# A change to a kernel

A Trainium2 kernel in raw Bass. Each change is traced through the code before it is run; then its result is given, and at the end why.

## The inputs

From the reference program:

~~~python
D_MODEL = 1024
BATCH = 1
SEQ = 512
DEPTH = 1
CTX_LEN = 256
GRID_W = 64
D_MIX = D_MODEL
HEAD_DIM = 64
ATT_HEADS = 8
ATT_KV_HEADS = 2
GQA_GROUP = ATT_HEADS // ATT_KV_HEADS
D_ATT = ATT_HEADS * HEAD_DIM
D_ATT_KV = ATT_KV_HEADS * HEAD_DIM
ATT_SCALE = HEAD_DIM ** -0.5
ROPE_THETA = 10000.0
ROPE_PAIRS = HEAD_DIM // 4
Q_BLOCK = 128
RWKV_HEADS = 8
RWKV_HEAD = 64
D_RWKV = RWKV_HEADS * RWKV_HEAD
D_DECAY_LORA = 64
D_AAA_LORA = 64
D_GATE_LORA = 128
D_RWKV_IN = 3 * D_RWKV + D_DECAY_LORA + D_AAA_LORA + D_GATE_LORA
D_IN = D_ATT + 2 * D_ATT_KV + D_RWKV_IN
ATT_CUTS = (D_ATT, D_ATT + D_ATT_KV, D_ATT + 2 * D_ATT_KV)
RWKV_CUTS = (D_RWKV, 2 * D_RWKV, 3 * D_RWKV, 3 * D_RWKV + D_DECAY_LORA,
             3 * D_RWKV + D_DECAY_LORA + D_AAA_LORA)
N_EXPERTS = 16
CAPACITY_FACTOR = 2
D_EXPERT = D_MODEL
N_MOD = 6
LN_EPS = 1e-5
RMS_EPS = 1e-6
GN_EPS = 64e-5
L2_EPS = 1e-12
ALPHA = (2.0 * DEPTH) ** 0.25
BETA = (8.0 * DEPTH) ** -0.25
DEPTH_2 = 2
N_HEADS_DIL = 6
def setup_inputs(seed=0):
    out = dict(first_inputs(seed))
    for name, value in second_inputs(seed + 1).items():
        if name != "x":
            out[name + "_2"] = value
    return out
def setup_inputs(seed=0):
    import zlib
    import numpy as np
    out = dict(_drawn_inputs(seed))
    spreads = {}
    factors = {'q_gain': 8.0,
     'k_gain': 8.0,
     'decay_up': 8.0,
     'lnx_g': 4.031,
     'lnx_b': 8.0,
     'diff_subln_gain_2': 4.851}
    for name, (base, spread) in spreads.items():
        noise = np.random.default_rng([zlib.crc32(name.encode()), seed]).standard_normal(out[name].shape)
        drawn = base * np.exp(spread * noise) if base else spread * noise
        out[name] = __import__('jax').numpy.asarray(drawn.astype(out[name].dtype))
    for name, factor in factors.items():
        out[name] = (out[name] * factor).astype(out[name].dtype)
    return out
~~~

## The kernel

This version passes the check below. Parts that the changes do not touch are left out, as marked.

~~~python
from contextlib import ExitStack
import math
import numpy as np
# ... lines 4 to 9 stand in the diff
P = 128
D = 1024
KD = D // P
T, TC = 512, 256
NT, NTC = T // P, TC // P
NTA = NT + NTC
NALL = T + TC
HD = 64
NH, NKV = 8, 2
NE, CAP = 16, 64
NRW = 14
FF = 2816
NF = FF // P
# ... lines 23 to 25 left out
SLOT = 4096
RING = 4
NEG = -1.0e30
def constants():
    t = np.arange(P)
    ident = np.eye(P, dtype=np.float32)
    cum = np.zeros((2, P, 258), np.float32)
# ... lines 33 to 35 left out
    first = (s <= mid) * 1.0
    cum[0, :, 0:128] = (s <= q) * 1.0 - first
# ... lines 38 to 60 left out
    before = np.zeros((P, NT, T), np.float32)
# ... lines 62 to 66 left out
    mult = np.zeros(rel.shape)
# ... lines 68 to 76 left out
    return {"k_ident": ident, "k_cum": cum, "k_gram": gram, "k_lev": lev, "k_ones2": ones2,
            "k_hsel": hsel, "k_rope": rope, "k_before": before, "k_slots": slots,
            "k_bias": np.ascontiguousarray(bias), "k_sb": np.ascontiguousarray(sb)}
class Marks:
    def __init__(self, known, final):
        self.known, self.now, self.final, self.sems = known, {}, final, {}
    def past(self, *key):
        lane, n = self.known.get(key, ("pe", 0))
        assert not self.final or key in self.known, key
        return self.sems[lane], n
class Lane:
    def __init__(self, name, engine, sem, marks):
        self.name, self.engine, self.sem, self.marks = name, engine, sem, marks
        self.wait_ge = engine.wait_ge
        self.n = 0
    def did(self, ins, *key):
        self.n += 1
        if key:
            self.marks.now[key] = (self.name, self.n)
    def name_last(self, *key):
        self.marks.now[key] = (self.name, self.n)
    def own(self):
        return self.sem, self.n
def build(nc, a, out, known, final, upto, debug):
    ctx = ExitStack()
    marks = Marks(known, final)
    with ctx:
# ... lines 104 to 120 stand in the diff
            def take(self, *shape):
                r = region(self.at, *shape)
                self.at += int(np.prod(shape))
                assert self.at <= self.end, ("arena", self.at, self.end)
                return r
            def branch(self):
                return Stack(self.at, self.end)
        lanes = {}
        for name, eng in (("pe", nc.tensor), ("act", nc.scalar), ("dve", nc.vector), ("pool", nc.gpsimd),
                          ("sp", nc.sync)):
# ... lines 131 to 134 left out
        ring_full = [sem(f"ring_full{i}") for i in range(RING)]
# ... lines 136 to 138 left out
        past = marks.past
        V, S, TE, G = nc.vector, nc.scalar, nc.tensor, nc.gpsimd
        views = {"final_x": None}
        def program(l_):
            me = l_
            n_loads, smalls, stages = [0], {}, []
            slot_fills = [0] * RING
            keep = Stack(RING * SLOT)
            def stream_many(parts):
                n = n_loads[0]
                n_loads[0] += 1
                at, views_ = (n % RING) * SLOT, []
                if me.name == "sp" and n >= RING:
                    me.wait_ge(*past("freed", n - RING))
                for shape, src in parts:
                    views_.append(region(at, *shape))
                    at += int(np.prod(shape))
                    if me.name == "sp":
                        me.engine.dma_start(views_[-1], src).then_inc(ring_full[n % RING], 16)
                slot_fills[n % RING] += 16 * len(parts)
                return (n, slot_fills[n % RING]), views_
            def stream(src, shape):
                n, v = stream_many([(shape, src)])
                return n, v[0]
            def hold_stream(after):
                if me.name == "sp":
                    for e in ("pe", "act", "dve", "pool"):
                        me.wait_ge(*past("end", after, e))
            def small(key, pairs, after=None):
                smalls[key] = (small_in[len(smalls)], 16 * len(pairs))
                if me.name == "sp":
                    if after:
                        for e in ("pe", "act", "dve", "pool"):
                            me.wait_ge(*past("end", after, e))
                    for dst, src in pairs:
                        me.engine.dma_start(dst, src).then_inc(smalls[key][0], 16)
            def stage(name, **fns):
                if me.name == "sp":
                    stages.append(name)
                    return
                fn = fns.get(me.name)
                if fn is not None:
                    if stages:
                        for other in ("pe", "act", "dve", "pool"):
                            me.wait_ge(*past("end", stages[-1], other))
# ... lines 184 to 190 stand in the diff
                            l.wait_ge(*past(name, "read", i - 8))
                        for n in g.get("loads", ()):
                            l.wait_ge(ring_full[n[0] % RING], n[1])
                        for k in g.get("have", ()):
# ... lines 195 to 200 stand in the diff
                            if m[0] == "t":
                                ins = TE.transpose(m[1](bank), m[2], m[3])
                            else:
                                ins = TE.matmul(m[1](bank), m[2], m[3], start=m[4], stop=m[5])
# ... lines 205 to 215 stand in the diff
                            if g["by"] == who:
                                l.wait_ge(*past(name, "made", i))
                                g["read"](l, banks[:, i % 8, :])
                                l.name_last(name, "read", i)
                        extra = act_extra if who == "act" else dve_extra
                        if extra:
                            extra(l)
                    return f
                stage(name, pe=f_pe, act=reader("act"), dve=reader("dve"), pool=pool_fn)
            def copy_out(dst, view=lambda b: b):
                def read(l, bank):
                    if l is act:
                        l.did(S.activation(dst, view(bank), ACT.Copy).then_inc(l.sem, 1))
                    else:
                        l.did(V.tensor_copy(dst, view(bank)).then_inc(l.sem, 1))
                return read
            def acc(view, pairs):
                n = len(pairs)
                return [("m", view, x, y, i == 0, i == n - 1) for i, (x, y) in enumerate(pairs)]
            def halves(i):
# ... lines 236 to 241 stand in the diff
            gt2 = keep.take(D)
            modcol = keep.take(48, 2)
            stats = keep.take(256)
            base = keep.branch()
            m = base.branch()
            c16, sil, sg16 = m.take(P), m.take(16), m.take(16)
            modrow, brow = m.take(6 * D), m.take(6 * D)
            small("mod", [(c16[0:8, :], a["c"].rearrange("o (k p) -> (o k) p", p=P)),
                          (c16[8:16, :], a["c_ctx"].rearrange("(k p) -> k p", p=P)),
                          (brow[0:1, :], a["b_ada"]), (brow[1:2, :], a["b_ada"])])
            def silu_c_read(l, bank):
                l.did(S.activation(sg16, bank[:, 0:16], ACT.Sigmoid).then_inc(l.sem, 1), "silu_c")
            def silu_c(l):
                l.wait_ge(*past("silu_c"))
                l.did(V.tensor_tensor(sil, banks[:, 0, 0:16], sg16, ALU.mult).then_inc(l.sem, 1))
            def fill_ones(l):
                l.did(G.memset(ones, 1.0).then_inc(l.sem, 1))
            products("c_T", [{"have": ("mod", "const"), "by": "act", "read": silu_c_read,
                              "mms": [("t", lambda b: b[:, 0:16], c16[0:16, :], ident[0:16, 0:16])]}],
                     dve_extra=silu_c, pool_fn=fill_ones)
            silv = sil.rearrange("p (v k) -> p k v", k=KD)
            w_ada = a["w_ada"][0].rearrange("(k p) n -> p k n", p=P)
            groups = []
            for n in range(12):
                ln, w = stream(w_ada[:, :, n * 512:(n + 1) * 512], (KD, 512))
                cs = slice(n * 512, (n + 1) * 512)
                def read(l, bank, cs=cs):
                    l.did(V.tensor_tensor(modrow[0:2, cs], bank[0:2, :], brow[0:2, cs], ALU.add).then_inc(l.sem, 1))
# ... lines 270 to 277 left out
            groups = [{"by": "dve", "read": modcol_read,
# ... lines 279 to 285 left out
            def norm_stage(name, src, dst, tiles, need, affine=None, into=None):
# ... lines 287 to 290 left out
                def f_dve(l):
# ... lines 292 to 304 left out
                    for i in range(tiles):
                        l.did(V.tensor_scalar(dst(i), src(i), mv[:, i, 0:1], rs[:, i:i + 1], ALU.subtract, ALU.mult).then_inc(l.sem, 1))
# ... lines 307 to 320 left out
            def transpose_groups(src, dst_of, n_tiles, tile0, nk, col=None, width=P):
                gs = []
                for k in range(nk):
                    def read(l, bank, k=k):
                        v = bank[:, 0:n_tiles * P]
                        if col is None:
                            if l is act:
                                l.did(S.activation(dst_of(k), v, ACT.Copy).then_inc(l.sem, 1))
# ... lines 329 to 341 left out
            hT = m.take(KD, NALL)
# ... lines 343 to 353 left out
            hT = m.take(KD, NALL)
# ... lines 355 to 379 left out
            products("cols", [{"have": ("cols",), "by": "dve", "read": cols_read,
                               "mms": [("t", lambda b: b[:, 0:34], rows[0:34, :], ident[0:34, 0:34])]}],
                     pool_fn=pad_zero)
            w_in = a["w_in"][0].rearrange("(k p) n -> p k n", p=P)
            ws = [stream(w_in[:, :, s * 512:(s + 1) * 512], (KD, 512)) for s in range(5)]
            groups = []
# ... lines 386 to 395 left out
            for j in range(NRW):
# ... lines 397 to 399 left out
                for t0, t1, o in ((0, T, 1), (T, NALL, 3)):
                    def read(l, bank, j=j, t0=t0, t1=t1, o=o):
                        if j >= 2 and t0 == 0:
                            l.wait_ge(*past("shifted", j - 2))
                        l.did(S.activation(pb[:, j % 2, t0 + o:t1 + o], bank[:, 0:t1 - t0], ACT.Copy).then_inc(l.sem, 1),
# ... lines 405 to 422 left out
            def attention(name, heads, width, score, val, dst, scale, bufs, bias=None, lam=None, need=()):
                units = [(i, h, t) for i, h in enumerate(heads) for t in range(NT)]
# ... lines 425 to 444 left out
                def f_pe(l):
                    for k in need:
                        l.wait_ge(*smalls[k])
                    def turn(u):
                        i, h, t = units[u]
                        l.wait_ge(*past(name, "P", u))
                        for g in range((n_key[t] + 3) // 4):
                            b, c = tb_of[u, g]
                            if c >= 3:
                                l.wait_ge(*past(name, "T", *by_cnt[c - 3]))
                            for j in range(4 * g, min(4 * g + 4, n_key[t])):
                                ins = TE.transpose(banks[:, b, (j - 4 * g) * P:(j - 4 * g + 1) * P],
                                                   sb(u)[:, j * P:(j + 1) * P], ident)
                            l.did(ins.then_inc(l.sem, 1), name, "turned", u, g)
                        if t == NT - 1:
                            if i >= 1:
                                l.wait_ge(*past(name, "out", i - 1))
                            for g in range((n_key[t] + 3) // 4):
                                l.wait_ge(*past(name, "T", u, g))
                            po = HD * (h % 2)
                            for j in range(n_key[t]):
                                q0 = 0 if full else j * P
                                ins = TE.matmul(banks[po:po + HD, 7, q0:T], val(h, j), pt[:, i % 2, j, q0:T],
                                                start=(j == 0), stop=(j == n_key[t] - 1))
                            l.did(ins.then_inc(l.sem, 1), name, "pv", i)
                    ahead = 3 if nset == 1 and not full else 2
                    for u in range(len(units) + lag):
                        if u < len(units):
                            i, h, t = units[u]
                            if u >= ahead:
                                l.wait_ge(*past(name, "E", u - ahead))
                            for s, pieces in enumerate(score(h, t)):
                                w = width(t)
                                for q, k, c, n in pieces:
                                    ins = TE.matmul(sc_view(u, s, w)[:, c:c + n], q, k, start=True, stop=True)
                            l.did(ins.then_inc(l.sem, 1), name, "S", u)
                        if u >= lag:
                            turn(u - lag)
                def f_dve(l):
# ... lines 484 to 497 left out
                                                         op0=ALU.mult, op1=ALU.add).then_inc(l.sem, 1), name, "P", u)
                        else:
                            l.did(V.tensor_scalar(p1, p1, c[:, 4:5], None, ALU.mult).then_inc(l.sem, 1), name, "P", u)
                    for u in range(len(units) + 1):
                        if u < len(units):
# ... lines 503 to 506 left out
                            if u >= 3:
                                l.wait_ge(*past(name, "turned", u - 3, (n_key[units[u - 3][2]] + 3) // 4 - 1))
# ... lines 509 to 522 left out
                def f_act(l):
                    def evac(u):
                        i, h, t = units[u]
                        for g in range((n_key[t] + 3) // 4):
# ... lines 527 to 529 left out
                            m_ = min(4, n_key[t] - 4 * g)
                            l.did(S.activation(pt[:, i % 2, 4 * g:4 * g + m_, t * P:(t + 1) * P],
                                               banks[:, tb_of[u, g][0], 0:m_ * P].rearrange("p (a b) -> p a b", b=P),
                                               ACT.Copy).then_inc(l.sem, 1), name, "T", u, g)
                        if t == NT - 1:
                            l.wait_ge(*past(name, "pv", i))
                            po = HD * (h % 2)
                            l.did(S.activation(dst(h), banks[po:po + HD, 7, :], ACT.Copy).then_inc(l.sem, 1), name, "out", i)
# ... lines 538 to 552 left out
            def part_two():
# ... lines 554 to 573 left out
                def qk_dve(l):
# ... lines 575 to 600 left out
                    for t in range(NT):
# ... lines 602 to 604 left out
                        cs = tab[:, 0].unsqueeze(1).to_broadcast([P, 10, 2, 16])
# ... lines 606 to 650 left out
            def part_three():
# ... lines 652 to 671 left out
                XT = high.take(CELLS, 2, 256)
# ... lines 673 to 743 left out
                def step(n):
# ... lines 745 to 846 left out
                    def lev_pe(l):
                        def second(i, q):
# ... lines 849 to 853 left out
                            for h in range(2):
# ... lines 855 to 857 left out
                                if i < 6:
                                    ins = TE.matmul(b[:, h * 256 + P:h * 256 + 256], p1, tt, start=True, stop=True)
                            l.did(ins.then_inc(l.sem, 1), lv, "XTmade", i, q)
                        for i in range(1, 7):
                            for q in range(CELLS):
# ... lines 863 to 869 left out
                                for h in range(2):
                                    ins = TE.matmul(b[:, h * P:(h + 1) * P], Al(q)[:, h * P:(h + 1) * P], XT[:, q, h, 0:P],
# ... lines 872 to 877 left out
                    def lev_act(l):
                        for i in range(1, 7):
                            for q in range(CELLS):
# ... lines 881 to 883 left out
                                l.did(S.activation(P1(q), banks[:, ((i - 1) * CELLS + q) % 4, 0:256], ACT.Copy).then_inc(l.sem, 1), lv, "P1", i, q)
# ... lines 885 to 894 left out
                    def seq_pe(l):
                        for d in range(2):
                            if n:
                                l.wait_ge(*past(sq_, "state", d))
                            for q in range(4 * d, 4 * d + 4):
# ... lines 900 to 902 left out
                                for h in range(2):
                                    ins = TE.matmul(banks[:, d, hd(q, h)], Gm[:, q, h, 256:384], vtm[:, order[d][n], hd(q, h)],
                                                    start=(n == 0), stop=(n == 0 or h == 1))
                            l.did(ins.then_inc(l.sem, 1), sq_, "Wmade", d)
                        for d in range(2):
                            l.wait_ge(*past(sq_, "W", d))
                            for q in range(4 * d, 4 * d + 4):
                                for h in range(2):
                                    ins = TE.matmul(banks[:, 2 + d, hd(q, h)], XT[:, q, h, 0:P], wu[:, 0, d, hd(q, h)],
                                                    start=True, stop=True)
                            l.did(ins.then_inc(l.sem, 1), sq_, "Umade", d)
                        for d in range(2):
                            l.wait_ge(*past(sq_, "U", d))
                            c = order[d][n]
                            if n < NTA - 1:
                                for q in range(4 * d, 4 * d + 4):
                                    js = slice((q % 4) * P, (q % 4 + 1) * P)
                                    TE.matmul(banks[:, 4 + d, js], BKt[:, q, 0, :], wu[:, 1, d, js], start=True, stop=False)
                                    ins = TE.matmul(banks[:, 4 + d, js], BKt[:, q, 1, :], vtm[:, c, js], start=False, stop=True)
                                l.did(ins.then_inc(l.sem, 1), sq_, "Smade", d)
                            if c < NT:
                                for q in range(4 * d, 4 * d + 4):
                                    TE.matmul(banks[:, 6 + d, (q % 4) * P:(q % 4 + 1) * P], RA[:, q, P:256], state[:, d, q % 4, :],
                                              start=True, stop=False)
                                    for h in range(2):
                                        TE.matmul(banks[:, 6 + d, hd(q, h)], Gm[:, q, h, 128:256], wu[:, 1, d, hd(q, h)],
                                                  start=False, stop=False)
                                        ins = TE.matmul(banks[:, 6 + d, hd(q, h)], Gm[:, q, h, 384:512], vtm[:, c, hd(q, h)],
                                                        start=False, stop=(h == 1))
                                l.did(ins.then_inc(l.sem, 1), sq_, "Ymade", d)
                    def seq_act(l):
                        for d in range(2):
                            l.wait_ge(*past(sq_, "Wmade", d))
                            l.did(S.activation(wu[:, 0, d, :], banks[:, d, :], ACT.Copy).then_inc(l.sem, 1), sq_, "W", d)
                        for d in range(2):
                            l.wait_ge(*past(sq_, "Umade", d))
                            l.did(S.activation(wu[:, 1, d, :], banks[:, 2 + d, :], ACT.Copy).then_inc(l.sem, 1), sq_, "U", d)
                    def seq_dve(l):
# ... lines 941 to 950 left out
                        for d in range(2):
# ... lines 952 to 964 left out
                            if c < NT:
                                l.wait_ge(*past(sq_, "Ymade", d))
                                first = order[1 - d].index(c) > n
                                if first:
                                    l.did(V.tensor_copy(ytm[:, c, :], banks[:, 6 + d, :]).then_inc(l.sem, 1))
                                else:
                                    l.did(V.tensor_tensor(ytm[:, c, :], banks[:, 6 + d, :], ytm[:, c, :], ALU.add).then_inc(l.sem, 1))
# ... lines 972 to 989 left out
                small("lnx", [(lg, a["lnx_g"].to_broadcast([P, 512])), (lb, a["lnx_b"].to_broadcast([P, 512]))],
                      after="rwkv5seq")
# ... lines 992 to 994 left out
                def gn_dve(l):
# ... lines 996 to 1000 left out
                    l.did(V.tensor_tensor(y3, y3, bc(mu8), ALU.subtract).then_inc(l.sem, 1))
# ... lines 1002 to 1026 left out
            def part_four():
                x1 = region(base.at, NT, D)
                xin_at, gt_at, y_at, hid_at = (base.at + n * D for n in (4, 12, 16, 24))
# ... lines 1030 to 1032 left out
                small("ln1", [(xr, a["x"][0].rearrange("(t p) n -> p t n", p=P)),
                              (g1, a["ln1_g"].to_broadcast([P, D])), (b1, a["ln1_b"].to_broadcast([P, D]))],
                      after="rwkv5seq")
# ... lines 1036 to 1069 left out
                before = sm.take(P)
# ... lines 1071 to 1074 left out
                def logits_read(l, bank):
# ... lines 1076 to 1078 left out
                    l.did(V.tensor_tensor(aff, lg, mx4.unsqueeze(2).to_broadcast([P, NT, NE]), ALU.subtract).then_inc(l.sem, 1), "router_in")
# ... lines 1080 to 1089 left out
                products("router", [{"have": ("router",), "by": "dve", "read": logits_read, "mms": [
# ... lines 1091 to 1093 left out
                    act_extra=router_act, dve_extra=router_dve)
# ... lines 1095 to 1102 left out
                def ranks(l):
                    l.engine.wait_ge(scratch_io, 32)
                    for t in range(NT):
                        for e in range(NE):
                            s_ = aff[:, t, e:e + 1]
# ... lines 1108 to 1162 left out
                hid = hb.take(2, D)
                sgt = hb.take(2, 512)
                hidT = hb.take(2, KD, P)
# ... lines 1166 to 1173 left out
                def gate_up(q):
                    for hf in range(2):
                        v = slice(hf * 512, hf * 512 + 512)
                        for kind in ("gate", "up"):
# ... lines 1178 to 1180 left out
                            if kind == "gate":
                                def first(l, bank, q=q, hf=hf):
                                    if 2 * q + hf >= 2:
                                        l.wait_ge(*past(ex_, "gated", 2 * q + hf - 2))
                                    l.did(S.activation(sgt[:, hf, :], bank, ACT.Sigmoid).then_inc(l.sem, 1), ex_, "sig", q, hf)
                                def read(l, bank, q=q, hf=hf, v=v):
                                    l.wait_ge(*past(ex_, "sig", q, hf))
                                    if q >= 2:
                                        l.wait_ge(*past(ex_, "turned", q - 2))
                                    l.did(V.tensor_tensor(hid[:, q % 2, v], bank, sgt[:, hf, :], ALU.mult).then_inc(l.sem, 1), ex_, "gated", 2 * q + hf)
                                g["first"] = ("act", first)
                            else:
                                def read(l, bank, q=q, hf=hf, v=v):
                                    l.wait_ge(*l.own())
                                    l.did(V.tensor_tensor(hid[:, q % 2, v], bank, hid[:, q % 2, v], ALU.mult).then_inc(l.sem, 1), ex_, "hid", q, hf)
                            g["read"] = read
                            gs.append(g)
                def down(q):
                    for hf in range(2):
# ... lines 1200 to 1202 left out
                        def read(l, bank, q=q, hf=hf):
                            if q >= 2:
                                l.wait_ge(*past(ex_, "downed", q - 2))
                            l.did(S.activation(hidT[:, q % 2, 4 * hf:4 * hf + 4, :], bank.rearrange("p (a b) -> p a b", b=P),
                                               ACT.Copy).then_inc(l.sem, 1), ex_, "hidT", q, hf)
# ... lines 1208 to 1210 left out
                        gs.append(g)
                    for hf in range(2):
                        v = slice(hf * 512, hf * 512 + 512)
                        w = pair_weights("down", q, hf)
                        g = {"by": halves(hf), "loads": [w[0][0], w[1][0]], "after": [(ex_, "hidT", q, 0), (ex_, "hidT", q, 1)],
                             "mms": two(w, lambda k, e, q=q: hidT[:, q % 2, k, 64 * e:64 * e + 64]),
                             "read": copy_out(ysb[:, q, v])}
                        if hf == 1:
                            g["name"] = (ex_, "downed", q)
                        gs.append(g)
                for q in range(NE // 2 + 1):
                    if q < NE // 2:
                        gate_up(q)
                    if q:
                        down(q - 1)
                products(ex_, gs)
                small("ln2", [(region(xin_at, D), a["ln2_g"].to_broadcast([P, D])),
                              (region(xin_at + D, D), a["ln2_b"].to_broadcast([P, D]))], after="experts")
                tmpx2 = region(xin_at + 2 * D, 2, 512)
                residual("scatter", None, gt2, x1, x1,
                         lambda q, t, hf: (GgT[:, q, t * P:(t + 1) * P], ysb[:, q, hf * 512:(hf + 1) * 512]), NE // 2, tmpx2, hv="ln2")
                norm_stage("norm_x2", lambda i: x1[:, i, :], lambda i: x1[:, i, :], NT, [],
                           affine=(region(xin_at, D), region(xin_at + D, D)))
# ... lines 1234 to 1240 stand in the diff
                ones2 = rest.take(P)
                sbk = rest.take(3, P)
                lamp = rest.take(2, 4, 32)
                lam = rest.take(8)
                st = rest.take(3, 8)
                ss = rest.take(16)
                grows = region(base.at + 4 * D, P)
                gains = a["norm_gains_2"]
                small("second", [(grows[0:96, :], gains.rearrange("l n (k p) -> (l n k) p", p=P)),
                                 (grows[96:98, 0:64], a["diff_subln_gain_2"]), (grows[96:98, 64:128], a["diff_subln_gain_2"]),
                                 (ones2, a["k_ones2"]), (sbk, a["k_sb"]),
                                 (lamp, a["diff_lambda_2"].rearrange("l a n -> (l a n)").unsqueeze(0).to_broadcast([P, 256]))],
                      after="norm_x2")
                lam_init = [0.8 - 0.6 * math.exp(-0.3 * l) for l in range(2)]
                def lam_dve(l):
# ... lines 1256 to 1261 left out
                    l.did(V.tensor_tensor(lam[:, 4:6], lv[:, :, 1], lv[:, :, 0], ALU.subtract).then_inc(l.sem, 1))
# ... lines 1263 to 1271 left out
                def between(name, coef, row, col, key=None):
                    ybank = lambda t: banks[:, 2 * t:2 * t + 2, :].rearrange("p a b -> p (a b)")
                    scr = region(rest_end, 2, D)
                    def f_act(l):
# ... lines 1276 to 1292 left out
                        for t in range(NT):
                            for hf in (1,):
                                l.wait_ge(*past(name, "turned", t, hf))
                                for i in range(4):
                                    k = 4 * hf + i
                                    if True:
                                        l.did(S.activation(hT[:, k, t * P:(t + 1) * P], banks[:, 2 * t + hf, i * P:(i + 1) * P],
                                                           ACT.Copy, scale=col(k)).then_inc(l.sem, 1))
# ... lines 1301 to 1333 left out
                    def evac(l, t):
                        for hf in (0,):
                            l.wait_ge(*past(name, "turned", t, hf))
                            for i in range(4):
                                k = 4 * hf + i
                                if True:
                                    l.did(V.tensor_scalar(hT[:, k, t * P:(t + 1) * P], banks[:, 2 * t + hf, i * P:(i + 1) * P],
                                                          col(k), None, ALU.mult).then_inc(l.sem, 1))
                    def f_pe(l):
                        if col is None:
                            return
                        for t in range(NT):
                            l.wait_ge(*past(name, "xs", t))
                            for hf in range(2):
                                for i in range(4):
                                    k = 4 * hf + i
# ... lines 1350 to 1355 stand in the diff
                body = rest.at
# ... lines 1357 to 1403 stand in the diff
                    qk = m5.take(16, T)
                    y_at_ = rest_end - 2 * D
                    odd_a = [region(y_at_ + 3 * 512, T), grow[:, 0:T], grow[:, T:2 * T]]
                    qz_a = lambda h: qk[:, h // 2, :] if h % 2 == 0 else odd_a[h // 2]
                    vt = m5.take(NT, D)
                    extra = m5.at
                    w_src = a["w_in_2"][l_].rearrange("(k p) n -> p k n", p=P)
                    ws = [stream(w_src[:, :, s_ * 512:(s_ + 1) * 512], (KD, 512)) for s_ in range(6)]
                    fm = {c * P: i for i, c in enumerate([0, 1, 2, 3, 4, 5, 9, 10, 11, 12, 15, 16, 17, 18, 19, 20])}
                    tm = {768: (256, 0), 1024: (128, 256), 1664: (256, 384), 2688: (384, 640)}
                    gs = []
                    for c0 in sorted(list(fm) + list(tm)):
                        n, w = ws[c0 // 512]
                        o = c0 % 512
                        if c0 in fm:
                            i = fm[c0]
                            def read(l, bank, i=i):
                                if 10 <= i < 13:
                                    if l is act:
                                        l.did(S.activation(qk[:, i, :], bank, ACT.Copy, scale=HD ** -0.5).then_inc(l.sem, 1))
                                    else:
                                        l.did(V.tensor_scalar(qk[:, i, :], bank, HD ** -0.5, None, ALU.mult).then_inc(l.sem, 1))
                                elif i < 3:
                                    for h in range(2):
                                        hs = slice(64 * h, 64 * h + 64)
# ... lines 1429 to 1458 left out
                    def pad_b_pool(l):
                        l.did(G.memset(region(body, 6 * T), 0.0).then_inc(l.sem, 1))
# ... lines 1461 to 1497 left out
                    products(nm + "sub", [{"by": "dve", "read": (lambda l, b, i=i: sub_read(l, b, i)),
                                           "mms": acc(lambda b: b, [(ones2, sq2[:, i, :])])} for i in range(2)],
                             act_extra=sub_act, dve_extra=sub_dve)
# ... lines 1501 to 1514 left out
                    def st_pe(l):
                        def zs(i, b0, start_only):
                            for s_ in (0, 1, 3, 2):
                                b, c, _ = where[s_]
                                n = T - s_ * P
                                ins = TE.matmul(banks[:, b0 + b, c:c + n], qk[:, 13 + i // 2, s_ * P:(s_ + 1) * P],
                                                qz_c(i)[:, s_ * P:T], start=True, stop=start_only)
                                if not start_only:
                                    for j in range(s_, NT):
                                        m_ = T - j * P
                                        oj = where[j][2]
                                        ins = TE.matmul(banks[:, b0 + b, c + (j - s_) * P:c + n], sbk[:, 0 if j == s_ else 1, :],
                                                        sp[:, i % 2, oj:oj + m_], start=False, stop=(j == NT - 1))
                            return ins
                        for i in range(6 + 2):
# ... lines 1530 to 1533 left out
                            if i >= 2:
# ... lines 1535 to 1539 left out
                                for j in range(NT):
                                    oj = where[j][2]
                                    ins = TE.matmul(banks[po:po + HD, 6 + h % 2, j * P:T], vt[:, j, 640 + h * HD:640 + (h + 1) * HD],
                                                    wt[:, h % 2, oj:oj + T - j * P], start=(j == 0), stop=(j == NT - 1))
                                l.did(ins.then_inc(l.sem, 1), nb, "pv", h)
# ... lines 1545 to 1572 left out
                    def out_copy(l, h):
                        po = half(h)
                        l.did(S.activation(mixT[po:po + HD, 5 + h // 2, :], banks[po:po + HD, 6 + h % 2, :], ACT.Copy).then_inc(l.sem, 1), nb, "o", h)
# ... lines 1576 to 1607 left out
                    def out_pe(l):
                        for hf, (n, w) in enumerate(wos):
                            l.wait_ge(ring_full[n[0] % RING], n[1])
                            for t in range(NT):
                                for k in range(KD):
                                    ins = TE.matmul(banks[:, 2 * t + hf, :], mixT[:, k, t * P:(t + 1) * P], w[:, k, :],
                                                    start=(k == 0), stop=(k == KD - 1))
                            l.did(ins.then_inc(l.sem, 1), nm, "out", hf)
# ... lines 1616 to 1637 left out
            if me.name == "sp":
# ... lines 1639 to 1643 left out
                for name in debug or ():
                    v = views[name]
                    shape = [v.shape[i] for i in range(len(v.shape))]
                    sends.append((nc.dram_tensor("dbg_" + name, shape, F32, kind="ExternalOutput").ap(), v))
# ... lines 1648 to 1652 left out
        def _(eng):
            program(lanes["sp"])
        @block.tensor
        def _(eng):
            program(pe)
        @block.scalar
        def _(eng):
            program(act)
        @block.vector
        def _(eng):
            program(dve)
        @block.gpsimd
        def _(eng):
# ... lines 1666 to 1692 left out
~~~

## The check

Each version is built for the chip and then run in the instruction-level simulator with its race detector on. The run must end, and the outputs must be finite and agree with the reference within bounds. A version can fail by a data race, a semaphore race, a deadlock, NaN or inf, wrong values, a read of memory that it has not written, or a refusal by the build. The simulator fills memory that was never written with NaN and refuses most reads of bytes that still belong to an earlier tile. The race detector takes semaphore waits and drains, with what follows from them, as order. Queue order serves between TensorE's matmuls and transposes, except in the row-tile case below; on another engine it does not order a compute instruction's write after an earlier compute instruction's read, whatever the distance. It also counts as data races, when nothing orders them, two engines on one PSUM bank and 32-partition quadrant, reads included; two matmuls from different row tiles of one tiling mode into one bank and quadrant; and two Pool instructions in which different Q7 cores both read or both write the same 16 partitions, the cores being counted from each operand's start partition. A wait on an engine's compute instruction covers its earlier compute instructions. Most reads of SBUF or PSUM bytes last written under another tensor's name are refused, padding included.

## Change 1, to the kernel above

~~~diff
--- before.py
+++ after.py
@@ -4,6 +4,7 @@
 import concourse.bass as bass
 from concourse import mybir
 F32 = mybir.dt.float32
+F32R = mybir.dt.float32r
 ALU = mybir.AluOpType
 ACT = mybir.ActivationFunctionType
 AX = mybir.AxisListType
@@ -104,17 +105,34 @@
         def sem(name):
             return ctx.enter_context(nc.semaphore(name))
         ARENA = 52992
-        arena = ctx.enter_context(nc.sbuf_tensor("arena", [P, ARENA], F32))
+        RING_WORDS = RING * SLOT
+        arena_at = (nc.sbuf_base + 31) // 32 * 32
+        ring = ctx.enter_context(nc.sbuf_tensor("ring", [P, RING_WORDS], F32))
+        arena = ctx.enter_context(nc.sbuf_tensor("arena", [P, ARENA - RING_WORDS], F32))
+        twins = {}
+        def parts_of(name, off, words):
+            if name not in twins:
+                twins[name] = nc.alloc_sbuf_tensor_at(name, [P, words], F32R, offset=arena_at + 4 * off)
+            t = twins[name]
+            def view(at, *shape):
+                assert off <= at and at + int(np.prod(shape)) <= off + words
+                return shaped(t[:, at - off:at - off + int(np.prod(shape))], shape)
+            return view
         banks = ctx.enter_context(nc.psum_tensor("banks", [P, 8, 512], F32))
         used = [0]
-        def region(off, *shape):
-            n = int(np.prod(shape))
-            assert off + n <= ARENA, (off, shape)
-            ap = arena[:, off:off + n]
+        def shaped(ap, shape):
             if len(shape) > 1:
                 names = " ".join("abcde"[:len(shape)])
                 ap = ap.rearrange(f"p ({names}) -> p {names}", **{k: v for k, v in zip("abcde", shape)})
             return ap
+        def region(off, *shape):
+            n = int(np.prod(shape))
+            if off < RING_WORDS:
+                assert off + n <= RING_WORDS, (off, shape)
+                return shaped(ring[:, off:off + n], shape)
+            assert off + n <= ARENA, (off, shape)
+            return shaped(arena[:, off - RING_WORDS:off - RING_WORDS + n], shape)
+        ring_r = parts_of("ring_r", 0, RING_WORDS)
         class Stack:
             def __init__(self, at, end=ARENA):
                 self.at, self.end = at, end
@@ -184,7 +202,27 @@
                     fn(me)
                 me.name_last("end", name, me.name)
                 stages.append(name)
-            def products(name, groups, act_extra=None, dve_extra=None, pool_fn=None):
+            def split(l, name, v, unit, depth):
+                x_, lo, hi, n = unit
+                if l is act:
+                    if n is not None:
+                        l.wait_ge(ring_full[n[0] % RING], n[1])
+                    if v >= depth:
+                        l.wait_ge(*past(name, "used", v - depth))
+                    l.did(S.activation(hi, x_, ACT.Copy).then_inc(l.sem, 1), name, "hi", v)
+                else:
+                    l.wait_ge(*past(name, "hi", v))
+                    l.did(V.tensor_tensor(lo, x_, hi, ALU.subtract).then_inc(l.sem, 1), name, "lo", v)
+            def three(view, parts, start=True, stop=True):
+                ms = []
+                for (xh_, xl_), (yh_, yl_) in parts:
+                    ms += [(xh_, yh_), (xh_, yl_), (xl_, yh_)]
+                return [("m", view, x_, y_, start and i == 0, stop and i == len(ms) - 1) for i, (x_, y_) in enumerate(ms)]
+            def products(name, groups, act_extra=None, dve_extra=None, pool_fn=None, units=(), depth=2, before=None):
+                def split_ahead(l, g, done):
+                    while done[0] < min(len(units), g.get("unit", -depth) + depth):
+                        split(l, name, done[0], units[done[0]], depth)
+                        done[0] += 1
                 def f_pe(l):
                     for i, g in enumerate(groups):
                         if i >= 8:
@@ -195,6 +233,8 @@
                             l.wait_ge(*smalls[k])
                         for key in g.get("after", ()):
                             l.wait_ge(*past(*key))
+                        if "unit" in g:
+                            l.wait_ge(*past(name, "lo", g["unit"]))
                         bank = banks[:, i % 8, :]
                         ms = g["mms"]
                         for j, m in enumerate(ms):
@@ -205,11 +245,17 @@
                         l.did(ins.then_inc(l.sem, 1), name, "made", i)
                         if "name" in g:
                             l.name_last(*g["name"])
+                        if "unit" in g:
+                            l.name_last(name, "used", g["unit"])
                         for n in g.get("loads", ()):
                             l.name_last("freed", n[0])
                 def reader(who):
                     def f(l):
+                        done = [0]
+                        if before:
+                            before(l)
                         for i, g in enumerate(groups):
+                            split_ahead(l, g, done)
                             if g.get("first", (None,))[0] == who:
                                 l.wait_ge(*past(name, "made", i))
                                 g["first"][1](l, banks[:, i % 8, :])
@@ -236,6 +282,7 @@
                 return "act" if i % 2 else "dve"
             ident = keep.take(P)
             ones = keep.take(P)
+            mixT_at = keep.at
             mixT = keep.take(8, T)
             small("const", [(ident, a["k_ident"])])
             gt1 = keep.take(D)
@@ -1234,7 +1281,8 @@
                 views.update(x2=x1)
             def part_five():
                 x = region(base.at, NT, D)
-                hT = region(base.at + 4 * D, KD, T)
+                hT_at = base.at + 4 * D
+                hT = region(hT_at, KD, T)
                 rest = Stack(base.at + 8 * D)
                 gcols = rest.take(98)
                 grow = rest.take(D)
@@ -1350,6 +1398,10 @@
                                     ins = TE.transpose(banks[:, 2 * t + hf, i * P:(i + 1) * P], ytmp[:, t % 2, k * P:(k + 1) * P], ident)
                                 l.did(ins.then_inc(l.sem, 1), name, "turned", t, hf)
                     stage(name, act=f_act, dve=f_dve, pe=f_pe)
+                rest.at += -rest.at % 8
+                ytmp_at = rest.at
+                ffn_r = parts_of("ffn_r", ytmp_at, ARENA - ytmp_at)
+                mix_r, h_r = parts_of("mix_r", mixT_at, KD * T), parts_of("h_r", hT_at, KD * T)
                 ytmp = rest.take(2, D)
                 rest_end = rest.at
                 rest.take(2, D)
@@ -1357,47 +1409,87 @@
                 gcol = lambda l, n: (lambda k: gcols[:, (l * 6 + n) * KD + k:(l * 6 + n) * KD + k + 1])
                 def ffn(l_, f_):
                     nm = f"ffn{l_}{f_}"
-                    hidT = region(body, NF, T)
-                    sgt = region(rest_end, 2, T)
+                    free = Stack(ytmp_at)
+                    hid_at = free.at
+                    hid = free.take(NF, T)
+                    hid_lo = ffn_r(hid_at, NF, T)
+                    DEPTH = 3
+                    hi_at = free.at
+                    free.take(DEPTH, 2048)
+                    his = [ffn_r(hi_at + i * 2048, 2048) for i in range(DEPTH)]
+                    hid_hi_at = free.at
+                    free.take(2, 2, T)
+                    hid_his = [ffn_r(hid_hi_at + i * 2 * T, 2, T) for i in range(2)]
+                    hT_hi, hT_lo = mix_r(mixT_at, KD, T), h_r(hT_at, KD, T)
                     wg, wu, wd = (a["w_ffn_" + n + "_2"][l_, f_] for n in ("gate", "up", "down"))
                     src = lambda w, c: w.rearrange("(k p) n -> p k n", p=P)[:, :, c * 256:(c + 1) * 256]
-                    gs = []
+                    def split_h(l):
+                        for i in range(4):
+                            ks = slice(2 * i, 2 * i + 2)
+                            split(l, nm + "h", i, (hT[:, ks, :], hT_lo[:, ks, :], hT_hi[:, ks, :], None), 4)
+                    gs, units = [], []
                     for s_ in range(NF // 2):
                         n, w = stream_many([((KD, 256), src(wg, s_)), ((KD, 256), src(wu, s_))])
+                        at_ = (n[0] % RING) * SLOT
                         for c in range(2):
                             f = 2 * s_ + c
-                            cs = slice(c * P, (c + 1) * P)
+                            cut = lambda ap, c=c: ap.rearrange("p (k c n) -> p k c n", k=16, c=2)[:, :, c, :]
+                            hi = his[f % DEPTH].rearrange("p (k n) -> p k n", n=P)
+                            lo = cut(ring_r(at_, SLOT))
+                            units.append((cut(region(at_, SLOT)), lo, hi, n))
                             def first(l, bank, f=f):
-                                if f >= 2:
-                                    l.wait_ge(*past(nm, "gated", f - 2))
-                                l.did(S.activation(sgt[:, f % 2, :], bank, ACT.Sigmoid).then_inc(l.sem, 1), nm, "sig", f)
+                                l.did(S.activation(hid[:, f, :], bank, ACT.Sigmoid).then_inc(l.sem, 1), nm, "sig", f)
                             def read(l, bank, f=f):
                                 l.wait_ge(*past(nm, "sig", f))
-                                l.did(V.tensor_tensor(hidT[:, f, :], bank, sgt[:, f % 2, :], ALU.mult).then_inc(l.sem, 1), nm, "gated", f)
+                                l.did(V.tensor_tensor(hid[:, f, :], bank, hid[:, f, :], ALU.mult).then_inc(l.sem, 1))
                             def read_up(l, bank, f=f):
                                 l.wait_ge(*l.own())
-                                l.did(V.tensor_tensor(hidT[:, f, :], bank, hidT[:, f, :], ALU.mult).then_inc(l.sem, 1), nm, "hid", f)
-                            gs.append({"by": "dve", "first": ("act", first), "read": read, "loads": [n],
-                                       "mms": acc(lambda b: b, [(w[0][:, k, cs], hT[:, k, :]) for k in range(KD)])})
-                            gs.append({"by": "dve", "read": read_up, "loads": [n],
-                                       "mms": acc(lambda b: b, [(w[1][:, k, cs], hT[:, k, :]) for k in range(KD)])})
-                    products(nm, gs)
-                    downs = []
+                                l.did(V.tensor_tensor(hid[:, f, :], bank, hid[:, f, :], ALU.mult).then_inc(l.sem, 1))
+                            for j in range(2):
+                                gs.append({"by": "dve", "read": read_up if j else read, "loads": [n], "unit": f,
+                                           "after": [(nm + "h", "lo", 3)] if not gs else [],
+                                           "mms": three(lambda b: b, [((hi[:, 8 * j + k, :], lo[:, 8 * j + k, :]),
+                                                                       (hT_hi[:, k, :], hT_lo[:, k, :])) for k in range(KD)])})
+                                if j == 0:
+                                    gs[-1]["first"] = ("act", first)
+                    products(nm, gs, units=units, depth=DEPTH, before=split_h)
+                    dn, pairs = nm + "down", NF // 2
+                    downs, w_units, h_units = [], [], []
                     for s_ in range((NF + 3) // 4):
                         m_ = min(4, NF - 4 * s_)
-                        downs.append(stream(wd.rearrange("(f p) n -> p f n", p=P)[:, 4 * s_:4 * s_ + m_, :], (m_, D)) + (m_,))
+                        downs.append(stream(wd.rearrange("(f p) n -> p f n", p=P)[:, 4 * s_:4 * s_ + m_, :], (m_, D)))
+                    for u in range(pairs):
+                        n, _ = downs[u // 2]
+                        at_ = (n[0] % RING) * SLOT + (u % 2) * 2 * D
+                        w_units.append((region(at_, 2, D), ring_r(at_, 2, D),
+                                        his[u % DEPTH].rearrange("p (f n) -> p f n", n=D), n))
+                        fs = slice(2 * u, 2 * u + 2)
+                        h_units.append((hid[:, fs, :], hid_lo[:, fs, :], hid_his[u % 2], None))
                     small(nm + "g", [(grow, gains[l_, 1 if f_ == 0 else 5, :].unsqueeze(0).to_broadcast([P, D]))], after=nm)
-                    def f_pe(l):
-                        for s_, (n, w, m_) in enumerate(downs):
-                            l.wait_ge(ring_full[n[0] % RING], n[1])
-                            for f in range(4 * s_, 4 * s_ + m_):
+                    def split_down(l):
+                        for u in range(pairs):
+                            split(l, dn + "h", u, h_units[u], 2)
+                            split(l, dn, u, w_units[u], DEPTH)
+                    def down_pe(l):
+                        for u in range(pairs):
+                            l.wait_ge(*past(dn, "lo", u))
+                            _, w_lo, w_hi, n = w_units[u]
+                            for c in range(2):
+                                f = 2 * u + c
                                 for t in range(NT):
+                                    ts = slice(t * P, (t + 1) * P)
                                     for hf in range(2):
-                                        ins = TE.matmul(banks[:, 2 * t + hf, :], hidT[:, f, t * P:(t + 1) * P],
-                                                        w[:, f - 4 * s_, hf * 512:(hf + 1) * 512], start=(f == 0), stop=(f == NF - 1))
-                            l.did(ins.then_inc(l.sem, 1), nm, "downed", s_)
-                            l.name_last("freed", n[0])
-                    stage(nm + "down", pe=f_pe)
+                                        ns = slice(hf * 512, (hf + 1) * 512)
+                                        h_hi, h_lo = hid_his[u % 2][:, c, ts], hid_lo[:, f, ts]
+                                        bank = banks[:, 2 * t + hf, :]
+                                        TE.matmul(bank, h_hi, w_hi[:, c, ns], start=(f == 0), stop=False)
+                                        TE.matmul(bank, h_hi, w_lo[:, c, ns], start=False, stop=False)
+                                        ins = TE.matmul(bank, h_lo, w_hi[:, c, ns], start=False, stop=(f == NF - 1))
+                            l.did(ins.then_inc(l.sem, 1), dn, "used", u)
+                            l.name_last(dn + "h", "used", u)
+                            if u % 2 or u == pairs - 1:
+                                l.name_last("freed", n[0])
+                    stage(dn, pe=down_pe, act=split_down, dve=split_down)
                 def mixer(l_):
                     nm = f"mix{l_}"
                     m5 = Stack(body)
~~~

### Trace

1. The diff, hunk by hunk.
- `F32R` is added as a dtype.
- The arena is split into `ring` (16384 words) and `arena` (36608 words). `parts_of` places F32R twins at `arena_at + 4 * off`. `region` picks by offset. The twin `ring_r` covers the ring.
- New `split` (ACT writes `hi`, DVE writes `lo = x_ - hi`), `three`, and `split_ahead` in `products`.
- `f_pe` waits on `(name, "lo", unit)` and names `"used"`. `reader` calls `before` and `split_ahead`.
- `mixT_at` and `hT_at` are recorded.
- `ytmp_at` is aligned to 8 words. Twins `ffn_r`, `mix_r`, `h_r` are created.
- `ffn`: `hid` starts at `ytmp_at`, followed by `his` (3×2048) and `hid_his` (2×1024). The gate, up and down matmuls take F32R operands. The down stage gains ACT and DVE work on banks 0 to 7.

2. Space. SBUF holds 16384 + 36608 = 52992 words, as before: 211,968 bytes. The twins alias existing bytes. Inside the arena, `keep` starts at 16384 and takes 128 + 128 + 4096 + gt1 1024 + 1024 + 96 + 256 = 6752, so `base.at` = 23136. `rest` starts at 31328 and takes 98 + 1024 + 128 + 384 + 256 + 8 + 24 + 16 = 1938, giving 33266, rounded to `ytmp_at` = 33272. The FFN takes 11264 + 6144 + 2048 = 19456 and ends at 52728, which is 264 words under 52992. The `Stack` assert holds.

3. Twin placement. `ring` is 65,536 bytes per partition, a multiple of 32. If the allocator starts at the rounded `sbuf_base`, `arena` begins at `arena_at + 4*16384` and the twins line up. The allocator is not among the printed lines. Twin offsets: `mixT_at` = 16640, `hT_at` = 27232, 33272, all 4-byte aligned as words.

4. Operand legality. ACT and DVE write F32R into SBUF, and each matmul in `three` takes two F32R operands (`hi`/`lo`, `hT_hi`/`hT_lo`) with an F32 PSUM output of 512 columns. The Trainium skill does not say whether ACT or DVE may write float32r. No printed line shows a refusal. The DMAs still target `region(...)`, F32, so no cast is asked of the SP queue.

5. `split_h` by hand. For i = 0..3, ACT copies `hT[:, ks, :]` (name `arena`) into `mix_r`. DVE waits `(nm+"h","hi",i)` and writes `h_r` over the same bytes as `hT`. ACT's read is covered by that wait. The PE's first group waits `(nm+"h","lo",3)`, which covers the earlier DVE writes and, through them, ACT's. `hT` was last written under `arena` by `between`. PE reads `hT_hi` under `mix_r` and `hT_lo` under `h_r`, the names last written. This step closes.

6. The weight units. Do `hi` and `lo` stay ordered? Unit f: ACT waits `ring_full`, and for v ≥ 3 waits `used v-3`. `split_ahead` on group unit u splits up to u+2: group 0 splits 0, 1, 2; group 2 (unit 1) splits 3, waiting on `used 0`, which is last named at group 1. PE group 1 needs only `lo 0`, done at DVE's group 0. At unit 10, v = 12 needs load 6 of this FFN, whose slot waits `freed` of load 2 (units 4, 5), long past. At unit 21, `min(22, 24)` stops the splitting. No cycle appears. `his[v % 3]` is rewritten after `used v-3`.

7. Names inside one ring slot. `cut` views a slot as k=16, c=2, n=128. Unit 2s writes the c=0 columns under `ring_r`; unit 2s+1 reads the c=1 columns under `ring`. These are disjoint 512-byte runs, with c=1 last written by the DMA under `ring`. DVE's `lo` write is in place, with identical patterns for `x_` and `lo`. The slot refill waits `freed`, named on PE after the last group of the load, which waited on the DVE `lo` of that unit and so on ACT's read. The DMA then rewrites all 4096 words under `ring`. A down load of m_ = 2 writes 2048 words, and only `u = 10` reads them, at offset 0. The slot names are consistent.

8. `hid[:, f, :]` and the banks. ACT writes the sigmoid after `made i`; DVE waits `sig f`, so ACT's read of the bank ends before DVE's. `read_up` waits `l.own()`. PE reuses a bank after `read i-8`, named on DVE. The removed wait on `gated f-2` guarded `sgt`, which is gone. `hid` overlays `ytmp` and `scr`, whose users ended before the stage's `end` waits. `grow` lies below `ytmp_at`, outside the new regions.

9. Down stage. ACT for u splits `hid` pair u into `hid_his[u % 2]` after `(dn+"h","used",u-2)`, then weights into `his[u % 3]` after `used u-3`. PE waits `(dn,"lo",u)`, the later of DVE's two writes, covering `h lo u`. Loads: u = 0, 1 use `downs[0]`; u = 10 uses `downs[5]`, freed by `u == pairs - 1`. Down loads 0 to 3 wait on frees from the gate stage; 4 and 5 on u = 1 and u = 3. Each bank gets one `start` at f = 0 and holds one group. Stage entry waits cover `his` from the gate stage. Ordered throughout.

10. Bytes left under a twin's name. After an FFN, `hT` bytes carry `h_r`, `mixT` bytes `mix_r`, and 33272 to 52728 `ffn_r`. Is any of them read under `arena` before a rewrite? `hT`: `evac` and `f_act` of `between` rewrite k = 0..7 for every t. `mixT`: the printed `out_copy` writes `mixT[po:po+HD, 5 + h//2, :]` for six heads, chunks 5 to 7; earlier FFN layers never read `mixT`, and `out_pe` reads what the mixer's three parts write, partly in lines left out. `body` moves by 6 words only. In the mixer, `odd_a[0] = region(y_at_ + 3*512, T)` lies inside `ytmp`, 34808 to 35320, now `ffn_r` after the down stage; the `between` that precedes the mixer feeds its transposes from both halves of `ytmp`, so those bytes are under `arena` again. The zero padding of `odd_a` and the use of `scr` are in lines left out. `pad_b_pool` memsets `region(body, 6*T)` before its reuse as `qz_b`, after the projection has written `qk` there. No printed line shows a stale read.

11. Values. hi·hi + hi·lo + lo·hi omits only lo·lo, a second-order term. `hT_hi` pairs with `hi[:, 8*j + k, :]`: k 0..7 is gate, 8..15 up, matching the slot order of `stream_many`. Column block c matches f = 2s + c. In down, `w_hi[:, c, ns]` is row block 2u + c. Indices agree.

12. Weighing. No race, cycle or index fault follows from the printed lines. Remaining risks, in order met: a build refusal on F32R writes or `alloc_sbuf_tensor_at`, then a read under `arena` of bytes left under `ffn_r` in the mixer's omitted lines. The riskiest new access is the ring refill over `ring_r` bytes, closed by `me.wait_ge(*past("freed", n - RING))` with PE's wait on `lo`. The forecast is a pass.

Verdict before the run: it passes the check (chance of passing: 62 in 100).

### Result

The version passed the check.

## Why change 1 passed

A near version read memory that it had not written, or went out of bounds:

~~~text
RuntimeError: Attempt to read data for sbuf tensor rest_r_50 (id: 8) accessed memory that's potentially conflicting with
  - arena (line 109, 
~~~

From that version to this one (the hunks that bear on the fault; 3 others are left out):

~~~diff
--- before.py
+++ after.py
@@ -106,24 +106,32 @@
             return ctx.enter_context(nc.semaphore(name))
         ARENA = 52992
+        RING_WORDS = RING * SLOT
         arena_at = (nc.sbuf_base + 31) // 32 * 32
-        arena = ctx.enter_context(nc.sbuf_tensor("arena", [P, ARENA], F32))
-        CUT = RING * SLOT
-        ring_r = nc.alloc_sbuf_tensor_at("ring_r", [P, CUT], F32R, offset=arena_at)
-        rest_r = nc.alloc_sbuf_tensor_at("rest_r", [P, ARENA - CUT], F32R, offset=arena_at + 4 * CUT)
+        ring = ctx.enter_context(nc.sbuf_tensor("ring", [P, RING_WORDS], F32))
+        arena = ctx.enter_context(nc.sbuf_tensor("arena", [P, ARENA - RING_WORDS], F32))
+        twins = {}
+        def parts_of(name, off, words):
+            if name not in twins:
+                twins[name] = nc.alloc_sbuf_tensor_at(name, [P, words], F32R, offset=arena_at + 4 * off)
+            t = twins[name]
+            def view(at, *shape):
+                assert off <= at and at + int(np.prod(shape)) <= off + words
+                return shaped(t[:, at - off:at - off + int(np.prod(shape))], shape)
+            return view
         banks = ctx.enter_context(nc.psum_tensor("banks", [P, 8, 512], F32))
         used = [0]
-        def region(off, *shape, parts=False):
-            n = int(np.prod(shape))
-            assert off + n <= ARENA, (off, shape)
-            if not parts:
-                ap = arena[:, off:off + n]
-            elif off < CUT:
-                ap = ring_r[:, off:off + n]
-            else:
-                ap = rest_r[:, off - CUT:off - CUT + n]
+        def shaped(ap, shape):
             if len(shape) > 1:
                 names = " ".join("abcde"[:len(shape)])
                 ap = ap.rearrange(f"p ({names}) -> p {names}", **{k: v for k, v in zip("abcde", shape)})
             return ap
+        def region(off, *shape):
+            n = int(np.prod(shape))
+            if off < RING_WORDS:
+                assert off + n <= RING_WORDS, (off, shape)
+                return shaped(ring[:, off:off + n], shape)
+            assert off + n <= ARENA, (off, shape)
+            return shaped(arena[:, off - RING_WORDS:off - RING_WORDS + n], shape)
+        ring_r = parts_of("ring_r", 0, RING_WORDS)
         class Stack:
             def __init__(self, at, end=ARENA):
@@ -196,6 +204,5 @@
                 stages.append(name)
             def split(l, name, v, unit, depth):
-                lo, hi, n = unit
-                x_ = lo.bitcast(F32)
+                x_, lo, hi, n = unit
                 if l is act:
                     if n is not None:
@@ -1415,5 +1427,5 @@
                         for i in range(4):
                             ks = slice(2 * i, 2 * i + 2)
-                            split(l, nm + "h", i, (hT_lo[:, ks, :], hT_hi[:, ks, :], None), 4)
+                            split(l, nm + "h", i, (hT[:, ks, :], hT_lo[:, ks, :], hT_hi[:, ks, :], None), 4)
                     gs, units = [], []
                     for s_ in range(NF // 2):
@@ -1424,6 +1436,6 @@
                             cut = lambda ap, c=c: ap.rearrange("p (k c n) -> p k c n", k=16, c=2)[:, :, c, :]
                             hi = his[f % DEPTH].rearrange("p (k n) -> p k n", n=P)
-                            lo = cut(region(at_, SLOT, parts=True))
-                            units.append((lo, hi, n))
+                            lo = cut(ring_r(at_, SLOT))
+                            units.append((cut(region(at_, SLOT)), lo, hi, n))
                             def first(l, bank, f=f):
                                 l.did(S.activation(hid[:, f, :], bank, ACT.Sigmoid).then_inc(l.sem, 1), nm, "sig", f)
@@ -1450,17 +1462,17 @@
                         n, _ = downs[u // 2]
                         at_ = (n[0] % RING) * SLOT + (u % 2) * 2 * D
-                        w_units.append((region(at_, 2, D, parts=True),
+                        w_units.append((region(at_, 2, D), ring_r(at_, 2, D),
                                         his[u % DEPTH].rearrange("p (f n) -> p f n", n=D), n))
                         fs = slice(2 * u, 2 * u + 2)
-                        h_units.append((hid_lo[:, fs, :], hid_his[u % DEPTH], None))
+                        h_units.append((hid[:, fs, :], hid_lo[:, fs, :], hid_his[u % 2], None))
                     small(nm + "g", [(grow, gains[l_, 1 if f_ == 0 else 5, :].unsqueeze(0).to_broadcast([P, D]))], after=nm)
                     def split_down(l):
                         for u in range(pairs):
-                            split(l, dn + "h", u, h_units[u], DEPTH)
+                            split(l, dn + "h", u, h_units[u], 2)
                             split(l, dn, u, w_units[u], DEPTH)
                     def down_pe(l):
                         for u in range(pairs):
                             l.wait_ge(*past(dn, "lo", u))
-                            w_lo, w_hi, n = w_units[u]
+                            _, w_lo, w_hi, n = w_units[u]
                             for c in range(2):
                                 f = 2 * u + c
~~~

The weak place is the source operand of `split`. F32R twins are separate tensors laid over the bytes of `ring` and `arena`, and the check's rule is that most reads of bytes last written under another tensor's name are refused.

The near version took its source as `x_ = lo.bitcast(F32)`, with `lo` a view of a twin: `ring_r` in the ring, `rest_r` beyond it. The bitcast changes the dtype, not the tensor. Its first split passed `hT_lo[:, ks, :]`, bytes that `between` had written through `hT`, under `arena`. The message names that tensor pair: a read of `rest_r_50` conflicting with `arena`. It does not name the instruction. It is likely ACT's `S.activation(hi, x_, ACT.Copy)` in `split_h`, which `before(l)` runs first.

This version carries the source as its own member, `x_, lo, hi, n = unit`, built from the tensor that wrote the bytes: `hT[:, ks, :]`, `cut(region(at_, SLOT))`, `region(at_, 2, D)`, `hid[:, fs, :]`. A twin is read only after it was written under its own name: DVE reads `hi` after `past(name, "hi", v)`, and TensorE reads `hi` and `lo` after `past(..., "lo", ...)`. In a ring slot the c=0 and c=1 columns are disjoint, so the second unit still finds `ring` bytes.

The rule comes from the check, not a skill page; the near version split the same tiles. Float32r behaviour on the chip: not run.

The trace in hindsight. The forecast was right. Steps 5 and 7 decided it: the `hT` and ring sources were traced to the name that last wrote them, which is what the near version broke. Step 12 ranked the ring refill as riskiest; the near run points to the `x_` read instead. One statement in step 1 is false: the ACT and DVE work that the down stage gains is `split_down`, which touches SBUF only; banks 0 to 7 are written there by TensorE alone. Step 2 assumed that no left-out line takes more from `rest`; step 3 rested on the unprinted allocator, step 4 on an open question about F32R writes, and step 10 on the left-out lines of `between` and the mixer. The pass settles, for the build and simulator only, that ACT and DVE writes to F32R are accepted and that no read which the check refuses is made under `arena` of a byte left under `ffn_r`, `mix_r` or `h_r`.

To carry over. When a change lays a second tensor over existing SBUF bytes, check for each read which tensor name last wrote those bytes. A `bitcast` of the alias keeps the alias's name, so an in-place split must take its source from the original tensor's view.
